# A change to a kernel

A Trainium2 kernel in Tile for eight cores. Each change is traced through the code before it is run; then its result is given, and at the end why.

## The inputs

From the reference program:

~~~python
D_MODEL = 1024
BATCH = 1
SEQ = 512
DEPTH = 1
CTX_LEN = 256
GRID_W = 64
CHUNK = 64
EPS = 1e-6
RET_HEADS = 4
RET_DK = 256
RET_DV = 512
RET_QK = RET_HEADS * RET_DK
RET_V = RET_HEADS * RET_DV
ROPE_THETA = 10000.0
ROPE_FREQS = RET_DK // 4
SSD_INNER = 2 * D_MODEL
SSD_HEADDIM = 64
SSD_HEADS = SSD_INNER // SSD_HEADDIM
SSD_GROUPS = 8
SSD_HPG = SSD_HEADS // SSD_GROUPS
SSD_STATE = 128
SSD_BC = SSD_GROUPS * SSD_STATE
SSD_CONV_W = 5
SSD_CONV_DIM = SSD_INNER + 2 * SSD_BC
SSD_NORM_GROUP = SSD_INNER // SSD_GROUPS
N_BRANCH = 2
IN_SIZES = (RET_QK, RET_QK, RET_V, RET_V, SSD_INNER, SSD_CONV_DIM, 2 * SSD_HEADS, N_BRANCH * D_MODEL)
IN_OFFSETS = tuple(int(o) for o in np.cumsum(IN_SIZES)[:-1])
IN_DIM = int(sum(IN_SIZES))
kernel_name = 'hybrid_retention_ssd_dit_layer'
_first_inputs = setup_float32
~~~

The reference program's inputs, by name, type and shape, before any split over the cores:

~~~text
x: bfloat16 [1, 512, 1024]
c: bfloat16 [1, 1024]
ctx: bfloat16 [1, 256, 1024]
c_ctx: bfloat16 [1024]
w_mod: bfloat16 [1, 1024, 3072]
b_mod: bfloat16 [1, 3072]
norm_pre_w: bfloat16 [1, 1024]
norm_post_w: bfloat16 [1, 1024]
w_in: bfloat16 [1, 1024, 14400]
ret_decay: bfloat16 [1, 2, 4]
ret_gn_w: bfloat16 [1, 2048]
ssd_conv_w: bfloat16 [1, 5, 4096]
ssd_conv_b: bfloat16 [1, 4096]
ssd_dt_bias: bfloat16 [1, 2, 32]
ssd_a_log: bfloat16 [1, 2, 32]
ssd_D: bfloat16 [1, 32]
ssd_norm_w: bfloat16 [1, 2048]
w_ret_o: bfloat16 [1, 2048, 1024]
w_ssd_o: bfloat16 [1, 2048, 1024]
w_out: bfloat16 [1, 1024, 1024]
~~~

## The kernel

This version passes the check below.

~~~python
import numpy as np
import ml_dtypes
import concourse.bass as bass
import concourse.tile as tile
from concourse import mybir
from concourse.kernels.custom_comms.mesh import (
    tile_mesh_allgather_device,
    tile_mesh_alltoall_device,
)
A8 = ("core_a", "core_b", "hbm")
GROUPS = [list(range(8))]
BF = mybir.dt.bfloat16
F32 = mybir.dt.float32
AF = mybir.ActivationFunctionType
ALU = mybir.AluOpType
EPS = 1e-6
def input_shard_spec():
    return {
        "w_mod": (None, None, A8),
        "b_mod": (None, A8),
        "ret_decay": (None, None, ("core_a", "core_b")),
        "ret_gn_w": (None, A8),
        "ssd_dt_bias": (None, None, A8),
        "ssd_a_log": (None, None, A8),
        "ssd_D": (None, A8),
        "ssd_norm_w": (None, A8),
    }
def rope_tables():
    t = np.arange(512)
    inv = 10000.0 ** (-np.arange(64, dtype=np.float64) / 64)
    ang = np.concatenate(
        [np.outer(inv, t // 64), np.outer(inv, t % 64)], axis=0
    )
    return np.concatenate([np.cos(ang), np.sin(ang)], axis=1).astype(ml_dtypes.bfloat16)
def kernel(tc, ins, outs):
    nc = tc.nc
    V, S, G, T, SP = nc.vector, nc.scalar, nc.gpsimd, nc.tensor, nc.sync
    out = outs[0]
    rope_dram = nc.inline_tensor(rope_tables(), name="rope_table")
    pid = nc.partition_id()
    head = pid // 2
    with tc.sbuf_pool(name="sb", bufs=1) as sb, tc.psum_pool(
        name="ps", bufs=1
    ) as pp:
        def sbt(shape, dt, name, bufs=1, tag=None):
            return sb.tile(shape, dt, name=name, tag=tag or name, bufs=bufs)
        def pst(name, dt=F32, cols=512):
            return pp.tile([128, cols], dt, name=name, tag="pj", bufs=5)
        def psx(name, dt=F32, cols=512):
            return pp.tile([128, cols], dt, name=name, tag="px", bufs=3)
        loads = {}
        def gate(load, *after):
            for a in after:
                tc.add_manual_dep(load.ins, a.ins.name, mybir.DependencyInfo(mybir.DependencyClass.Sync, mybir.DependencyReason.DATA), reason="load order")
            return load
        E = mybir.EngineType
        order = tc.manual_schedule(engines={E.PE, E.Activation, E.DVE, E.SP})
        order.__enter__()
        rowsa = sbt([16, 128], BF, "rowsa")
        rowsb = sbt([11, 128], BF, "rowsb")
        rowsc = sbt([12, 128], BF, "rowsc")
        wmod = sbt([128, 8, 384], BF, "wmod", tag="w2")
        xl = sbt([128, 4, 1024], BF, "xl", tag="w0")
        xc = sbt([128, 2, 1024], BF, "xc", tag="zg")
        cwb = sbt([6, 4096], BF, "cwb", tag="w3")
        bcb = sbt([128, 22], BF, "bcb")
        wx = sbt([128, 8, 512], BF, "wx", tag="w1")
        wv = sbt([128, 8, 264], BF, "wv")
        wdt = sbt([128, 8, 64], BF, "wdt")
        xlv = ins["x"][0].rearrange("(a p) d -> p a d", p=128)
        xcv = ins["ctx"][0].rearrange("(a p) d -> p a d", p=128)
        win = ins["w_in"][0].rearrange("(k p) n -> p k n", p=128)
        SP.dma_start(out=rowsa[0:8, :], in_=ins["c"].rearrange("o (a p) -> (o a) p", p=128))
        S.dma_start(out=rowsa[8:16, :], in_=ins["c_ctx"].rearrange("(a p) -> a p", p=128))
        wm1 = SP.dma_start(out=wmod[:], in_=ins["w_mod"][0].rearrange("(k p) n -> p k n", p=128))
        S.dma_start(out=rowsb[0:3, :], in_=ins["b_mod"].rearrange("o (b p) -> (o b) p", p=128))
        SP.dma_start(out=xl[:, 0, :], in_=xlv[:, 0, :])
        S.dma_start(out=rowsb[3:11, :], in_=ins["norm_pre_w"].rearrange("o (a p) -> (o a) p", p=128))
        SP.dma_start(out=xl[:, 1, :], in_=xlv[:, 1, :])
        S.dma_start(out=xl[:, 2, :], in_=xlv[:, 2, :])
        SP.dma_start(out=xl[:, 3, :], in_=xlv[:, 3, :])
        onesf = sbt([128, 128], F32, "onesf")
        V.memset(onesf[:], 1.0)
        idf = sbt([128, 128], F32, "idf")
        warm = sbt([128, 1], F32, "warm")
        S.activation(warm[:], onesf[:, 0:1], AF.Tanh)
        def sel(o, op, sign):
            G.affine_select(out=o[:], in_=onesf[:], pattern=[[-sign, 128]], compare_op=op, fill=0.0, base=0, channel_multiplier=sign)
        sel(idf, ALU.is_equal, 1)
        onesb = sbt([128, 512], BF, "onesb", tag="qkraw0")
        V.memset(onesb[:], 1.0)
        ident = sbt([128, 128], BF, "ident")
        V.tensor_copy(ident[:], idf[:])
        negh = sbt([128, 8], F32, "negh")
        V.memset(negh[:], -0.5)
        epsc = sbt([128, 2], F32, "epsc")
        V.memset(epsc[:, 0:1], EPS)
        V.memset(epsc[:, 1:2], 4 * EPS)
        G.dma_start(out=cwb[0:5, :], in_=ins["ssd_conv_w"][0])
        G.dma_start(out=cwb[5:6, :], in_=ins["ssd_conv_b"][:, :])
        ssq = sbt([128, 2, 6], F32, "ssq")
        sqj = sbt([128, 512], BF, "sqj", tag="ssrc")
        sqj2 = sbt([128, 512], BF, "sqj2", tag="srcv")
        rst = sbt([128, 6], F32, "rst")
        diag = sbt([128, 6, 128], BF, "diag")
        hl = sbt([128, 8, 512], BF, "hl")
        hc = sbt([128, 8, 256], BF, "hc")
        scl = sbt([128, 8, 2], F32, "scl")
        def rows_sq(t):
            src = xl[:, t, :] if t < 4 else xc[:, t - 4, :]
            S.activation(sqj[:], src[:, 0:512], AF.Square, accum_out=ssq[:, 0, t : t + 1])
            V.scalar_tensor_tensor(sqj2[:], src[:, 512:1024], 1.0, src[:, 512:1024], ALU.mult, ALU.mult, accum_out=ssq[:, 1, t : t + 1])
        def rows_pow(a, n):
            V.tensor_tensor(ssq[:, 0, a : a + n], ssq[:, 0, a : a + n], ssq[:, 1, a : a + n], ALU.add)
            S.activation(rst[:, a : a + n], ssq[:, 0, a : a + n], AF.Sqrt, bias=epsc[:, 0:1], scale=1.0 / 1024)
            V.reciprocal(rst[:, a : a + n], rst[:, a : a + n])
        def rows_diag(a, n):
            for t in range(a, a + n):
                V.tensor_scalar(diag[:, t, :], ident[:], rst[:, t : t + 1], None, ALU.mult)
        def htr(d, src, n, o):
            p = psx("phl", F32, 128 * n)
            for t in range(n):
                T.matmul(p[:, 128 * t : 128 * t + 128], src[:, t, 128 * d : 128 * d + 128], diag[:, o + t, :], start=True, stop=True)
            return p
        def hev(d, p, dst, c):
            if d % 2 == 0:
                V.tensor_scalar(dst[:, d, :], p[:], scl[:, d, c : c + 1], modv[:, d, c : c + 1], ALU.mult, ALU.add)
            else:
                S.activation(dst[:, d, :], p[:], AF.Identity, bias=modv[:, d, c : c + 1], scale=scl[:, d, c : c + 1])
        pr1 = psx("pr1", BF, 64)
        T.transpose(pr1[:, 0:16], rowsa[:], ident[0:16, 0:16])
        scb = sbt([128, 2, 8], BF, "scb")
        th = sbt([128, 16], F32, "th")
        S.activation(th[:], pr1[:, 0:16], AF.Tanh, scale=0.5)
        S.activation(warm[:], epsc[:, 0:1], AF.Sqrt)
        V.scalar_tensor_tensor(scb[:].rearrange("p a b -> p (a b)"), th[:], 1.0, pr1[:, 0:16], ALU.add, ALU.mult)
        warmp = pst("warmp")
        def warm_pe(n):
            for i in range(n):
                T.matmul(warmp[:], onesb[:, 0:128], onesb[:], start=True, stop=True)
        warm_pe(5)
        pm = psx("pm", F32, 8)
        for b in range(3):
            for k in range(8):
                T.matmul(pm[:, 2 * b : 2 * b + 2], wmod[:, k, 128 * b : 128 * b + 128], scb[:, :, k], start=(k == 0), stop=(k == 7))
        pr1b = psx("pr1b", BF, 64)
        T.transpose(pr1b[:, 0:11], rowsb[:], ident[0:11, 0:11])
        v1b = sbt([128, 11], F32, "v1b")
        V.tensor_copy(v1b[:], pr1b[:, 0:11])
        mods = sbt([128, 3, 2], F32, "mods")
        warm_pe(11)
        modi = V.scalar_tensor_tensor(mods[:], pm[:, 0:6].rearrange("p (a b) -> p a b", b=2), 0.5, v1b[:, 0:3].unsqueeze(2).to_broadcast([128, 3, 2]), ALU.mult, ALU.add)
        moda = sbt([128, 8, 6], F32, "moda")
        tile_mesh_allgather_device(tc, moda[:], mods[:].rearrange("p a b -> p (a b)"), "R p f -> S p R f", replica_groups=GROUPS, stream="mod")
        modv = moda[:].rearrange("p r (b c) -> p (r b) c", c=2)
        lastsend = [modi]
        modtrig = tc.last_collective.last_trigger
        queue = []
        def load(o, i, depth=2):
            d = SP.dma_start(out=o, in_=i)
            if len(queue) < depth:
                gate(d, lastsend[0])
            else:
                gate(d, queue[-depth])
            queue.append(d)
        for t in range(2):
            gate(SP.dma_start(out=xc[:, t, :], in_=xcv[:, t, :]), wm1)
        load(wx[:, :, 0:256], win[:, :, bass.ds(pid * 256 + 8192, 256)], 4)
        load(wx[:, :, 256:384], win[:, :, bass.ds(pid * 128 + 10240, 128)], 4)
        load(wx[:, :, 384:512], win[:, :, bass.ds(pid * 128 + 11264, 128)], 4)
        SP.dma_start(out=bcb[:, 0:8], in_=ins["ssd_dt_bias"].rearrange("o a b -> (o a b)").partition_broadcast(128))
        SP.dma_start(out=bcb[:, 8:16], in_=ins["ssd_a_log"].rearrange("o a b -> (o a b)").partition_broadcast(128))
        load(wdt[:], win[:, :, 12288:12352], 4)
        load(wv[:, :, 0:256], win[:, :, bass.ds(pid * 256 + 2048, 256)], 4)
        SP.dma_start(out=bcb[:, 16:20], in_=ins["ssd_D"].rearrange("o a -> (o a)").partition_broadcast(128))
        SP.dma_start(out=bcb[:, 20:22], in_=ins["ret_decay"].rearrange("o a b -> (o a b)").partition_broadcast(128))
        wkq = sbt([128, 2, 8, 256], BF, "wkq", tag="w3")
        wk, wq = wkq[:, 0], wkq[:, 1]
        load(wk, win[:, :, bass.ds(head * 256 + 1024, 256)], 4)
        load(wq, win[:, :, bass.ds(head * 256, 256)], 4)
        rope = sbt([128, 1024], BF, "rope", tag="rsrc")
        load(rope[:], rope_dram[:, :], 4)
        wzg = sbt([128, 8, 512], BF, "wzg")
        load(wzg[:, :, 0:256], win[:, :, bass.ds(pid * 256 + 6144, 256)], 4)
        load(wzg[:, :, 256:512], win[:, :, bass.ds(pid * 256 + 4096, 256)], 4)
        SP.dma_start(out=rowsc[0:8, :], in_=ins["norm_post_w"].rearrange("o (a p) -> (o a) p", p=128))
        SP.dma_start(out=rowsc[8:10, :], in_=ins["ret_gn_w"].rearrange("o (a p) -> (o a) p", p=128))
        SP.dma_start(out=rowsc[10:12, :], in_=ins["ssd_norm_w"].rearrange("o (a p) -> (o a) p", p=128))
        wgt = sbt([128, 8, 256], BF, "wgt")
        load(wgt[:, :, 0:128], win[:, :, bass.ds(pid * 128 + 12352, 128)], 4)
        load(wgt[:, :, 128:256], win[:, :, bass.ds(pid * 128 + 13376, 128)], 4)
        wso = sbt([128, 16, 1024], BF, "wso")
        wsov = ins["w_ssd_o"][0].rearrange("(k p) n -> p k n", p=128)
        wrov = ins["w_ret_o"][0].rearrange("(k p) n -> p k n", p=128)
        wov = ins["w_out"][0].rearrange("(k p) n -> p k n", p=128)
        for i in range(8):
            load(wso[:, 2 * i : 2 * i + 2, :], wsov[:, 2 * i : 2 * i + 2, :])
        for t in range(4):
            rows_sq(t)
        rows_pow(0, 4)
        rows_diag(0, 4)
        V.scalar_tensor_tensor(scl[:], modv[:, 8:16, :], 1.0, v1b[:, 3:11].unsqueeze(2).to_broadcast([128, 8, 2]), ALU.add, ALU.mult)
        cwx = sbt([6, 512], BF, "cwx")
        V.tensor_copy(cwx[:, 0:256], cwb[:, bass.ds(pid * 256, 256)])
        V.tensor_copy(cwx[:, 256:384], cwb[:, bass.ds(pid * 128 + 2048, 128)])
        V.tensor_copy(cwx[:, 384:512], cwb[:, bass.ds(pid * 128 + 3072, 128)])
        pxl = [pst(f"pxl{ct}") for ct in range(2)]
        ph = {}
        for d in range(3):
            ph[d] = htr(d, xl, 4, 0)
        for d in range(8):
            hev(d, ph[d], hl, 0)
            for ct in range(2):
                T.matmul(pxl[ct][:], wx[:, d, 128 * ct : 128 * ct + 128], hl[:, d, :], start=(d == 0), stop=(d == 7))
            if d + 3 < 8:
                ph[d + 3] = htr(d + 3, xl, 4, 0)
        mgt = sbt([128, 128], F32, "mgt")
        mlt = sbt([128, 128], F32, "mlt")
        mle = sbt([128, 128], F32, "mle")
        mge = sbt([128, 128], F32, "mge")
        half = sbt([128, 128], F32, "half")
        ui = sbt([128, 896], F32, "ui")
        with tc.issue_after(modtrig.ins):
            sel(mgt, ALU.is_gt, 1)
            sel(mge, ALU.is_ge, 1)
            sel(mlt, ALU.is_gt, -1)
            sel(mle, ALU.is_ge, -1)
            G.memset(half[:], 0.0)
            for a in range(2):
                for b in range(2):
                    G.tensor_copy(half[64 * a : 64 * a + 64, 64 * b : 64 * b + 64], idf[64 * a : 64 * a + 64, 64 * a : 64 * a + 64])
            G.iota(ui[:], pattern=[[1, 896]], base=-384, channel_multiplier=-1, allow_small_or_imprecise_dtypes=True)
        pr2 = psx("pr2", BF, 64)
        for ct in range(4):
            T.transpose(pr2[:, 6 * ct : 6 * ct + 6], cwx[:, 128 * ct : 128 * ct + 128], ident[0:6, 0:6])
        v2 = sbt([128, 4, 6], F32, "v2")
        V.tensor_copy(v2[:].rearrange("p a b -> p (a b)"), pr2[:, 0:24])
        dgw = sbt([128, 20, 128], BF, "dgw", tag="xw")
        for ct in range(4):
            G.tensor_tensor(dgw[:, 5 * ct : 5 * ct + 5, :], ident[:].unsqueeze(1).to_broadcast([128, 5, 128]), v2[:, ct, 0:5].unsqueeze(2).to_broadcast([128, 5, 128]), ALU.mult)
        act = [sbt([128, 768 if ct < 3 else 512], BF, f"act{ct}") for ct in range(4)]
        raws, rawcs = {}, {}
        def xl_mm(ct):
            p = pst("pxl")
            for k in range(8):
                T.matmul(p[:], wx[:, k, 128 * ct : 128 * ct + 128], hl[:, k, :], start=(k == 0), stop=(k == 7))
            return p
        def xl_ev(ct, p):
            raw = sbt([128, 516], BF, f"raw{ct}", 4, tag="raw")
            G.memset(raw[:, 0:2], 0.0)
            G.memset(raw[:, 514:516], 0.0)
            (S.copy if ct % 2 else V.tensor_copy)(raw[:, 2:514], p[:])
            raws[ct] = raw
        def xc_mm(ct):
            p = pst("pxc", F32, 256)
            for k in range(8):
                T.matmul(p[:], wx[:, k, 128 * ct : 128 * ct + 128], hc[:, k, :], start=(k == 0), stop=(k == 7))
            rawc = sbt([128, 260], BF, f"rawc{ct}", 3, tag="rawc")
            G.memset(rawc[:, 0:2], 0.0)
            G.memset(rawc[:, 258:260], 0.0)
            V.tensor_copy(rawc[:, 2:258], p[:])
            rawcs[ct] = rawc
        def conv(ct):
            a, nt = act[ct], (768 if ct < 3 else 512)
            q = pst("pcv")
            for k in range(5):
                T.matmul(q[:], dgw[:, 5 * ct + k, :], raws[ct][:, k : k + 512], start=(k == 0), stop=(k == 4))
            S.activation(a[:, nt - 512 : nt], q[:], AF.Silu, bias=v2[:, ct, 5:6])
        def convc(ct):
            q = pst("pcvc", F32, 256)
            for k in range(5):
                T.matmul(q[:], dgw[:, 5 * ct + k, :], rawcs[ct][:, k : k + 256], start=(k == 0), stop=(k == 4))
            S.activation(act[ct][:, 0:256], q[:], AF.Silu, bias=v2[:, ct, 5:6])
        bcf = sbt([128, 22], F32, "bcf")
        vt = sbt([128, 6, 256], BF, "vt")
        dtr = sbt([128, 6, 8], F32, "dtr")
        def vproj(t):
            p = pst("pv", F32, 264)
            for k in range(8):
                lh = hc[:, k, 128 * t : 128 * t + 128] if t < 2 else hl[:, k, 128 * (t - 2) : 128 * (t - 2) + 128]
                T.matmul(p[:], lh, wv[:, k, :], start=(k == 0), stop=(k == 7))
            S.copy(vt[:, t, :], p[:, 0:256])
            V.tensor_tensor(dtr[:, t, :], p[:, 256:264], bcf[:, 0:8], ALU.add)
        perms = {}
        def perm(w, nm):
            res = []
            for b in range(2):
                o = sbt([128, 8, 128], BF, f"{nm}perm{b}", tag=f"{nm}perm{b}")
                V.tensor_copy(o[:].rearrange("p k (a f) -> p k a f", a=2), w.rearrange("p k (a b f) -> p k b a f", a=2, b=2)[:, :, b])
                res.append(o)
            perms[nm] = res
        rows_sq(4)
        rows_sq(5)
        rows_pow(4, 2)
        p2 = xl_mm(2)
        xl_ev(0, pxl[0])
        xl_ev(1, pxl[1])
        rows_diag(4, 2)
        xl_ev(2, p2)
        V.tensor_copy(bcf[:], bcb[:])
        ph = {}
        for d in range(3):
            ph[d] = htr(d, xc, 2, 4)
        p3 = pst("pxl")
        for d in range(8):
            hev(d, ph[d], hc, 1)
            T.matmul(p3[:], wx[:, d, 384:512], hl[:, d, :], start=(d == 0), stop=(d == 7))
            if d + 3 < 8:
                ph[d + 3] = htr(d + 3, xc, 2, 4)
        V.tensor_copy(wv[:, :, 256:260], wdt[:, :, bass.ds(pid * 4, 4)])
        V.tensor_copy(wv[:, :, 260:264], wdt[:, :, bass.ds(pid * 4 + 32, 4)])
        xl_ev(3, p3)
        vproj(2)
        vproj(3)
        vproj(4)
        vproj(5)
        vproj(0)
        vproj(1)
        perm(wk, "k")
        xc_mm(0)
        xc_mm(1)
        xc_mm(2)
        xs0, xs1, bT, cT = act
        mgtb = sbt([128, 128], BF, "mgtb")
        mltb = sbt([128, 128], BF, "mltb")
        mleb = sbt([128, 128], BF, "mleb")
        mgeb = sbt([128, 128], BF, "mgeb")
        for o, i in ((mgtb, mgt), (mltb, mlt), (mleb, mle), (mgeb, mge)):
            V.tensor_copy(o[:], i[:])
        dgD = sbt([128, 4, 128], BF, "dgD")
        for h in range(4):
            V.tensor_scalar(dgD[:, h, :], ident[:], bcf[:, 16 + h : 17 + h], None, ALU.mult)
        dtf = dtr[:].rearrange("p a b -> p (a b)")
        dt = sbt([128, 6, 8], F32, "dt")
        S.activation(dt[:].rearrange("p a b -> p (a b)"), dtf, AF.Softplus)
        lg = sbt([128, 2], F32, "lg")
        S.activation(lg[:], bcf[:, 20:22], AF.Softplus, scale=-1.0)
        negA = sbt([128, 8], F32, "negA")
        S.activation(negA[:], bcf[:, 8:16], AF.Exp)
        av = sbt([128, 6, 8], F32, "av")
        V.scalar_tensor_tensor(av[:], dt[:], -1.0, negA[:].unsqueeze(1).to_broadcast([128, 6, 8]), ALU.mult, ALU.mult)
        conv(0)
        conv(1)
        pcs = psx("pcs", F32, 144)
        T.matmul(pcs[:, 0:24], mgt[:], av[:, :, 0:4], start=True, stop=True)
        T.matmul(pcs[:, 24:48], mlt[:], av[:, :, 4:8], start=True, stop=True)
        T.matmul(pcs[:, 48:72], mle[:], av[:, :, 0:4], start=True, stop=True)
        T.matmul(pcs[:, 72:96], mge[:], av[:, :, 4:8], start=True, stop=True)
        T.matmul(pcs[:, 96:144], onesf[:], av[:].rearrange("p a b -> p (a b)"), start=True, stop=True)
        ee = sbt([128, 144], F32, "ee")
        S.activation(ee[:], pcs[:], AF.Exp)
        wfb = sbt([128, 6, 2, 4], F32, "wfb")
        eev = ee[:, 0:48].rearrange("p (d c h) -> p c d h", d=2, c=6)
        V.tensor_tensor(wfb[:], eev, dt[:].rearrange("p c (d h) -> p c d h", d=2), ALU.mult)
        eiv = ee[:, 48:96].rearrange("p (d c h) -> p c d h", d=2, c=6)
        etot = ee[:, 96:144].rearrange("p (c d h) -> p c d h", c=6, d=2)
        ddt = sbt([128, 6, 4], F32, "ddt")
        V.tensor_tensor(ddt[:], dt[:, :, 0:4], dt[:, :, 4:8], ALU.subtract)
        nlb = sbt([128, 1], F32, "nlb")
        V.tensor_copy(nlb[:], lg[:, 1:2])
        lnq = -float(np.log(16.0))
        bfc = sbt([128, 3], F32, "bfc")
        V.tensor_scalar(lg[:], lg[:], -1.0, None, ALU.mult)
        V.memset(bfc[:, 2:3], lnq)
        V.tensor_scalar(bfc[:, 0:1], lg[:, 0:1], 256.0, lnq, ALU.mult, ALU.add)
        V.tensor_scalar(bfc[:, 1:2], lg[:, 1:2], 512.0, lnq, ALU.mult, ALU.add)
        tu = sbt([128, 896], F32, "tu")
        tb = sbt([128, 896], F32, "tb")
        V.tensor_scalar(tu[:], ui[:], 0.0, lg[:, 0:1], ALU.max, ALU.mult)
        V.tensor_scalar(tb[:], ui[:], 0.0, nlb[:, 0:1], ALU.min, ALU.mult)
        V.tensor_tensor(tu[:], tu[:], tb[:], ALU.add)
        conv(2)
        conv(3)
        convc(0)
        convc(1)
        convc(2)
        perm(wq, "q")
        mms = {}
        def mmul(c):
            cc = c + 2
            mm = sbt([128, 4, 128], BF, "mm", 4, tag="raw")
            for h in range(4):
                V.tensor_scalar(mm[:, h, :], mleb[:], ddt[:, cc, h : h + 1], dt[:, cc, 4 + h : 5 + h], ALU.mult, ALU.add)
            mms[c] = mm
        for c in range(4):
            mmul(c)
        cos, sin = rope[:, 0:512], rope[:, 512:1024]
        qkraw = {}
        def qk_mm(nm, b):
            p = pst("pqk")
            for k in range(8):
                T.matmul(p[:], perms[nm][b][:, k, :], hl[:, k, :], start=(k == 0), stop=(k == 7))
            r = sbt([128, 512], BF, f"{nm}raw{b}", tag=f"qkraw{b}")
            S.copy(r[:], p[:])
            qkraw[nm, b] = r
        def qk_rope(nm):
            res = []
            for b in range(2):
                o = sbt([128, 512], BF, f"{nm}rot{b}")
                t1 = sbt([128, 512], BF, "ropet", 2)
                t2 = sbt([128, 512], BF, "ropet", 2)
                V.tensor_tensor(t1[:], qkraw[nm, b][:], cos, ALU.mult)
                V.tensor_tensor(t2[:], qkraw[nm, 1 - b][:], sin, ALU.mult)
                V.tensor_tensor(o[:], t1[:], t2[:], ALU.subtract if b == 0 else ALU.add)
                res.append(o)
            return res
        xst = sbt([128, 6, 256], BF, "xst")
        bt = sbt([128, 6, 128], BF, "bt")
        xw = sbt([128, 6, 2, 256], BF, "xw")
        def tok(c):
            p = psx("ptr", BF, 384)
            T.transpose(p[:, 0:128], xs0[:, 128 * c : 128 * c + 128], ident[:])
            T.transpose(p[:, 128:256], xs1[:, 128 * c : 128 * c + 128], ident[:])
            T.transpose(p[:, 256:384], bT[:, 128 * c : 128 * c + 128], ident[:])
            S.copy(xst[:, c, :], p[:, 0:256])
            V.tensor_copy(bt[:, c, :], p[:, 256:384])
        def weigh(c):
            V.tensor_tensor(
                xw[:, c].rearrange("p d (h e) -> p d h e", h=4),
                xst[:, c, :].rearrange("p (h e) -> p h e", h=4).unsqueeze(1).to_broadcast([128, 2, 4, 64]),
                wfb[:, c].unsqueeze(3).to_broadcast([128, 2, 4, 64]),
                ALU.mult,
            )
        qk_mm("k", 0)
        tok(2)
        tok(3)
        qk_mm("k", 1)
        tok(4)
        tok(5)
        weigh(2)
        weigh(3)
        kcx = []
        for b in range(2):
            p = pst("pkc", F32, 256)
            for k in range(8):
                T.matmul(p[:], perms["k"][b][:, k, :], hc[:, k, :], start=(k == 0), stop=(k == 7))
            r = sbt([128, 256], BF, f"kcx{b}")
            S.copy(r[:], p[:])
            kcx.append(r)
        tok(0)
        tok(1)
        weigh(0)
        weigh(1)
        kl = qk_rope("k")
        pS = psx("pS")
        for c in range(4):
            T.matmul(pS[:, 128 * c : 128 * c + 128], bT[:, 256 + 128 * c : 384 + 128 * c], cT[:, 128 * c : 128 * c + 128], start=True, stop=True)
        ssc = sbt([128, 4, 128], BF, "ssc")
        S.copy(ssc[:].rearrange("p c i -> p (c i)"), pS[:])
        pin = [sbt([128, 2, 4, 128], BF, f"pin{i}", tag=f"kperm{i}") for i in range(2)]
        les = {}
        def seg(c):
            cc = c + 2
            rf = sbt([128, 4, 128], BF, "rf", 2)
            rb = sbt([128, 4, 128], BF, "rb", 2)
            G.tensor_tensor(rf[:], mleb[:].unsqueeze(1).to_broadcast([128, 4, 128]), av[:, cc, 0:4].unsqueeze(2).to_broadcast([128, 4, 128]), ALU.mult)
            G.tensor_tensor(rb[:], mgeb[:].unsqueeze(1).to_broadcast([128, 4, 128]), av[:, cc, 4:8].unsqueeze(2).to_broadcast([128, 4, 128]), ALU.mult)
            p = psx("pseg")
            T.matmul(p[:], mgtb[:], rf[:].rearrange("p h i -> p (h i)"), start=True, stop=False)
            T.matmul(p[:], mltb[:], rb[:].rearrange("p h i -> p (h i)"), start=False, stop=True)
            le = sbt([128, 4, 128], BF, "le", 4)
            S.activation(le[:].rearrange("p h i -> p (h i)"), p[:], AF.Exp)
            les[c] = le
        def segmul(c):
            mm = mms[c]
            V.tensor_tensor(mm[:], mm[:], ssc[:, c, :].unsqueeze(1).to_broadcast([128, 4, 128]), ALU.mult)
            V.tensor_tensor(pin[c // 2][:, c % 2], mm[:], les[c][:], ALU.mult)
        st = sbt([128, 4, 2, 256], BF, "st")
        s0 = sbt([128, 2, 256], BF, "s0")
        def contr(c, d):
            p = psx("pct", F32, 256)
            T.matmul(p[:], bt[:, c, :], xw[:, c, d, :], start=True, stop=True)
            return p
        def bch(c, d):
            return etot[:, c, d].unsqueeze(2).to_broadcast([128, 4, 64])
        def hv(ap):
            return ap.rearrange("p (h e) -> p h e", h=4)
        def state0(d):
            p = contr((0, 1)[d], d)
            V.tensor_copy(s0[:, d, :], p[:])
        def step(i, d):
            tgts = [2, 3, 4, 5] if d == 0 else [5, 4, 3, 2]
            c = ([1 - d] + tgts[:3])[i]
            prev = s0[:, d, :] if i == 0 else st[:, tgts[i - 1] - 2, d, :]
            p = contr(c, d)
            tm = sbt([128, 256], BF, "stm", 4)
            V.tensor_tensor(hv(tm[:]), hv(prev), bch(c, d), ALU.mult)
            V.tensor_tensor(st[:, tgts[i] - 2, d, :], tm[:], p[:], ALU.add)
        qk_mm("q", 0)
        seg(0)
        seg(1)
        qk_mm("q", 1)
        seg(2)
        seg(3)
        state0(0)
        state0(1)
        weigh(4)
        weigh(5)
        step(0, 0)
        step(0, 1)
        dl = sbt([128, 896], BF, "dl")
        S.activation(dl[:], tu[:], AF.Exp, bias=bfc[:, 2:3])
        df = sbt([128, 640], F32, "df", tag="tu")
        db = sbt([128, 640], F32, "db", tag="tb")
        S.activation(df[:], ui[:, 256:896], AF.Exp, bias=bfc[:, 0:1], scale=lg[:, 0:1])
        S.activation(db[:], ui[:, 256:896], AF.Exp, bias=bfc[:, 1:2], scale=nlb[:, 0:1])
        dc = sbt([128, 640], BF, "dc")
        zg = sbt([128, 4, 512], BF, "zg")
        def zgproj(t):
            p = pst("pzg")
            for k in range(8):
                T.matmul(p[:], hl[:, k, 128 * t : 128 * t + 128], wzg[:, k, :], start=(k == 0), stop=(k == 7))
            S.activation(zg[:, t, :], p[:], AF.Silu)
        ql = qk_rope("q")
        zgproj(0)
        step(1, 0)
        step(1, 1)
        zgproj(1)
        pr = sbt([128, 6, 512], BF, "pr")
        def score(j):
            p = pst("psc")
            for b in range(2):
                lh = kcx[b][:, 128 * j : 128 * j + 128] if j < 2 else kl[b][:, 128 * (j - 2) : 128 * (j - 2) + 128]
                T.matmul(p[:], lh, ql[b][:], start=(b == 0), stop=(b == 1))
            if j < 2:
                o = 128 - 128 * j
                dec = dc[:, o : o + 512]
            else:
                o = 384 - 128 * (j - 2)
                dec = dl[:, o : o + 512]
            V.tensor_tensor(pr[:, j, :], p[:], dec, ALU.mult)
        for j in (2, 3):
            score(j)
        step(2, 0)
        step(2, 1)
        for j in (4, 5):
            score(j)
        V.tensor_tensor(dc[:], df[:], db[:], ALU.add)
        score(0)
        score(1)
        step(3, 0)
        step(3, 1)
        zgproj(2)
        for c in range(4):
            segmul(c)
        pr1c = psx("pr1c", BF, 64)
        T.transpose(pr1c[:, 0:12], rowsc[:], ident[0:12, 0:12])
        v1c = sbt([128, 12], F32, "v1c")
        V.tensor_copy(v1c[:], pr1c[:, 0:12])
        yr = sbt([128, 4, 256], BF, "yr", tag="tb")
        stt = sbt([128, 8], F32, "stt")
        sj = sbt([128, 256], BF, "sj", 2)
        def pv(i):
            p = psx("ppv", F32, 256)
            for j in range(6):
                T.matmul(p[:], pr[:, j, 128 * i : 128 * i + 128], vt[:, j, :], start=(j == 0), stop=(j == 5))
            S.activation(yr[:, i, :], p[:], AF.Identity, accum_out=stt[:, i : i + 1])
            S.activation(sj[:], p[:], AF.Square, accum_out=stt[:, 4 + i : 5 + i])
        for i in range(4):
            pv(i)
        sta = sbt([128, 8, 8], F32, "sta")
        tile_mesh_allgather_device(tc, sta[:], stt[:], "R p f -> S p R f", replica_groups=GROUPS, stream="stat")
        zgproj(3)
        wro = [sbt([128, 4, 1024], BF, f"wro{i}", tag=f"w{i}") for i in range(4)]
        wo = [sbt([128, 4, 1024], BF, f"wo{i}", tag=("wzg", "hl")[i]) for i in range(2)]
        for i in range(8):
            load(wro[i // 2][:, 2 * (i % 2) : 2 * (i % 2) + 2, :], wrov[:, 2 * i : 2 * i + 2, :])
        xres = sbt([128, 512], BF, "xres")
        for hf in range(2):
            load(xres[64 * hf : 64 * hf + 64, :], ins["x"][0][bass.ds(pid * 64, 64), 512 * hf : 512 * hf + 512])
        for i in range(4):
            load(wo[i // 2][:, 2 * (i % 2) : 2 * (i % 2) + 2, :], wov[:, 2 * i : 2 * i + 2, :])
        gw = sbt([128, 8], BF, "gw")
        V.tensor_tensor(gw[:], modv[:, 16:24, 0], v1c[:, 0:8], ALU.mult)
        pgw = psx("pgw")
        for b in range(8):
            hf = b // 4
            T.matmul(pgw[64 * hf : 64 * hf + 64, 128 * (b % 4) : 128 * (b % 4) + 128], gw[:, b : b + 1].to_broadcast([128, 64]), ident[:], start=True, stop=True)
        gwb = sbt([128, 512], F32, "gwb", tag="qperm0")
        S.copy(gwb[:], pgw[:])
        yz = sbt([128, 4, 256], BF, "yz", tag="tu")
        sq2 = sbt([128, 4], F32, "sq2")
        rs2 = sbt([128, 4], F32, "rs2")
        yis = {}
        def inter(c):
            p = psx("pin_")
            T.matmul(p[:], cT[:, 128 * c : 128 * c + 128], st[:, c].rearrange("p d f -> p (d f)"), start=True, stop=True)
            yi = sbt([128, 2, 256], BF, "yi", 2)
            V.tensor_tensor(
                yi[:].rearrange("p d (h e) -> p d h e", h=4),
                p[:].rearrange("p (d h e) -> p d h e", d=2, h=4),
                eiv[:, c + 2].unsqueeze(3).to_broadcast([128, 2, 4, 64]),
                ALU.mult,
            )
            yis[c] = yi
        def yout(c):
            py = psx("py", F32, 256)
            yi = yis[c]
            for h in range(4):
                hs = slice(64 * h, 64 * h + 64)
                T.matmul(py[:, hs], pin[c // 2][:, c % 2, h, :], xst[:, c + 2, hs], start=(h == 0), stop=False)
                T.matmul(py[:, hs], dgD[:, h, :], xst[:, c + 2, hs], start=False, stop=False)
            T.matmul(py[:], ident[:], yi[:, 0, :], start=False, stop=False)
            T.matmul(py[:], ident[:], yi[:, 1, :], start=False, stop=True)
            V.tensor_tensor(yz[:, c, :], py[:], zg[:, c, 0:256], ALU.mult)
            S.activation(sj[:], yz[:, c, :], AF.Square, accum_out=sq2[:, c : c + 1])
        inter(0)
        inter(1)
        for c in range(4):
            yout(c)
            if c + 2 < 4:
                inter(c + 2)
        V.tensor_scalar(sq2[:], sq2[:], 1.0 / 256, EPS, ALU.mult, ALU.add)
        G.tensor_tensor(rs2[:], sq2[:], negh[:, 0:4], ALU.pow)
        ssrc = sbt([128, 8, 2, 64], BF, "ssrc")
        srcv = sbt([128, 8, 128], BF, "srcv")
        rsrc = sbt([128, 8, 2, 64], BF, "rsrc")
        rrcv = sbt([128, 8, 128], BF, "rrcv", tag="qperm1")
        def transpose_out(y, dst, wcol):
            for kt in range(2):
                p = psx("pto", BF, 512)
                for c in range(4):
                    T.transpose(p[:, 128 * c : 128 * c + 128], y[:, c, 128 * kt : 128 * kt + 128], ident[:])
                pv_, w = p[:].rearrange("p (s t) -> p s t", t=64), v1c[:, 8 + wcol + kt : 9 + wcol + kt]
                if kt == 0:
                    V.tensor_scalar(dst[:, :, kt, :], pv_, w, None, ALU.mult)
                else:
                    S.activation(dst[:, :, kt, :], pv_, AF.Copy, scale=w)
        gsrc = sbt([128, 8, 2, 64], BF, "gsrc")
        grcv = sbt([128, 8, 128], BF, "grcv")
        def gateproj(b):
            p = pst("pgt")
            for k in range(8):
                T.matmul(p[:], wgt[:, k, 128 * b : 128 * b + 128], hl[:, k, :], start=(k == 0), stop=(k == 7))
            S.activation(gsrc[:, :, b, :], p[:].rearrange("p (s t) -> p s t", t=64), AF.Tanh, scale=0.5)
        pst2 = sbt([128, 2, 8], F32, "pst2")
        V.tensor_copy(pst2[:], sta[:, bass.ds(head * 2, 2), :])
        mom = sbt([128, 8], F32, "mom")
        V.tensor_tensor(mom[:], pst2[:, 0, :], pst2[:, 1, :], ALU.add)
        V.tensor_scalar(mom[:], mom[:], 1.0 / 512, None, ALU.mult)
        var = sbt([128, 4], F32, "var")
        V.tensor_tensor(var[:], mom[:, 0:4], mom[:, 0:4], ALU.mult)
        V.scalar_tensor_tensor(var[:], mom[:, 4:8], EPS, var[:], ALU.add, ALU.subtract)
        rs3 = sbt([128, 4], F32, "rs3")
        G.tensor_tensor(rs3[:], var[:], negh[:, 0:4], ALU.pow)
        for c in range(4):
            V.tensor_scalar(yz[:, c, :], yz[:, c, :], rs2[:, c : c + 1], None, ALU.mult)
        gateproj(0)
        transpose_out(yz, ssrc, 2)
        tile_mesh_alltoall_device(tc, srcv[:], ssrc[:].rearrange("p s b t -> p s (b t)"), replica_groups=GROUPS, stream="ssd")
        for i in range(4):
            V.tensor_scalar(yr[:, i, :], yr[:, i, :], mom[:, i : i + 1], rs3[:, i : i + 1], ALU.subtract, ALU.mult)
            V.tensor_tensor(yr[:, i, :], yr[:, i, :], zg[:, i, 256:512], ALU.mult)
        gateproj(1)
        tile_mesh_alltoall_device(tc, grcv[:], gsrc[:].rearrange("p s b t -> p s (b t)"), replica_groups=GROUPS, stream="gate")
        transpose_out(yr, rsrc, 0)
        tile_mesh_alltoall_device(tc, rrcv[:], rsrc[:].rearrange("p s b t -> p s (b t)"), replica_groups=GROUPS, stream="ret")
        gv = grcv[:].rearrange("p r (b t) -> p r b t", b=2)
        def oproj(w, rcv, b, nm, lo, hi, o, p):
            for ct in range(lo, hi):
                for k in range(16):
                    T.matmul(p[:, 64 * ct : 64 * ct + 64], w[k // 4][:, k % 4, 128 * ct : 128 * ct + 128], rcv[:, k // 2, 64 * (k % 2) : 64 * (k % 2) + 64], start=(k == 0), stop=(k == 15))
            V.scalar_tensor_tensor(o[:, lo:hi, :], gv[:, lo:hi, b, :], 1.0, p[:, 64 * lo : 64 * hi].rearrange("p (c t) -> p c t", t=64), ALU.add, ALU.mult)
        os_ = sbt([128, 8, 64], BF, "os_")
        or_ = sbt([128, 8, 64], BF, "or_")
        mg = sbt([128, 8, 64], BF, "mg")
        oproj([wso[:, 4 * i : 4 * i + 4, :] for i in range(4)], srcv, 1, "pos", 0, 8, os_, pst("pos"))
        S.activation(warm[:], epsc[:, 0:1], AF.Sqrt)
        por = [pst("por0"), pst("por1")]
        po = pst("po")
        def wout(lo, hi):
            V.tensor_tensor(mg[:, lo:hi, :], os_[:, lo:hi, :], or_[:, lo:hi, :], ALU.add)
            for ct in range(lo, hi):
                for hf in range(2):
                    T.matmul(po[64 * hf : 64 * hf + 64, :], mg[:, ct, :], wo[ct // 4][:, ct % 4, 512 * hf : 512 * hf + 512], start=(ct == 0), stop=(ct == 7))
        oproj(wro, rrcv, 0, "por", 0, 6, or_, por[0])
        oproj(wro, rrcv, 0, "por", 6, 8, or_, por[1])
        wout(0, 6)
        wout(6, 8)
        so = sbt([128, 1], F32, "so")
        oj = sbt([128, 512], BF, "oj", tag="qkraw0")
        S.activation(oj[:], po[:], AF.Square, accum_out=so[:])
        of = sbt([128, 512], F32, "of", tag="wgt")
        V.tensor_tensor(of[:], po[:], gwb[:], ALU.mult)
        pss = psx("pss", F32, 2)
        T.matmul(pss[:, 0:1], half[:], so[:], start=True, stop=True)
        rs4 = sbt([128, 1], F32, "rs4")
        S.activation(rs4[:], pss[:, 0:1], AF.Sqrt, bias=epsc[:, 1:2], scale=1.0 / 1024)
        V.reciprocal(rs4[:], rs4[:])
        ob = sbt([128, 512], BF, "ob")
        V.scalar_tensor_tensor(ob[:], of[:], rs4[:, 0:1], xres[:], ALU.mult, ALU.add)
        oa = sbt([128, 8, 512], BF, "oa", tag="wso")
        tile_mesh_allgather_device(tc, oa[:], ob[:], "R p f -> S p R f", replica_groups=GROUPS, stream="out")
        ov = out[0].rearrange("(r t) (h c) -> h t r c", t=64, h=2)
        SP.dma_start(out=ov[0], in_=oa[0:64])
        S.dma_start(out=ov[1], in_=oa[64:128])
        order.__exit__(None, None, None)
~~~

## The check

Each version is built for the chip and then run in the instruction-level simulator with its race detector on. The run must end, and the outputs must be finite and agree with the reference within bounds. A version can fail by a data race, a semaphore race, a deadlock, NaN or inf, wrong values, a read of memory that it has not written, or a refusal by the build. The simulator fills memory that was never written with NaN and refuses most reads of bytes that still belong to an earlier tile. Tile gives a tile its slot at its first write; tiles of one tag take their slots in the order in which the code first writes them, while other ready work may be reordered; a deadlock over slots is found when the kernel is built.

## Change 1, to the kernel above

~~~diff
--- before.py
+++ after.py
@@ -3,6 +3,11 @@
 import concourse.bass as bass
 import concourse.tile as tile
 from concourse import mybir
+from concourse.libnrt import (
+    PhysicalAddress,
+    get_dma_mask_from_physical,
+    logical_to_physical_core_id,
+)
 from concourse.kernels.custom_comms.mesh import (
     tile_mesh_allgather_device,
     tile_mesh_alltoall_device,
@@ -690,8 +695,19 @@
         ob = sbt([128, 512], BF, "ob")
         V.scalar_tensor_tensor(ob[:], of[:], rs4[:, 0:1], xres[:], ALU.mult, ALU.add)
         oa = sbt([128, 8, 512], BF, "oa", tag="wso")
-        tile_mesh_allgather_device(tc, oa[:], ob[:], "R p f -> S p R f", replica_groups=GROUPS, stream="out")
+        order.__exit__(None, None, None)
+        with tc.collective(replica_groups=GROUPS, shared_outs=[oa[:]], sems=1, stream="out") as cc:
+            (recv,) = cc.sems
+            for arm in tc.SwitchCoreId([E.Pool]):
+                rank = arm.logical % 8
+                first = logical_to_physical_core_id(arm.logical - rank, arm.node_id_4, trn_type="TRN2")
+                node = [logical_to_physical_core_id(arm.logical - rank + r, arm.node_id_4, trn_type="TRN2") for r in range(8)]
+                masks = [get_dma_mask_from_physical(p, first) for p in node]
+                to = PhysicalAddress.from_phys(first)
+                cc.remote_dma(oa[:, rank, :], ob[:], remote_sem=recv, pid=to.pnc, routing_id=to.rid, dma_engine_mask=masks[rank])
+                if rank == 0:
+                    cc.wait_inc(recv, sum(bin(m).count("1") for m in masks), acquire=[oa[:]])
         ov = out[0].rearrange("(r t) (h c) -> h t r c", t=64, h=2)
-        SP.dma_start(out=ov[0], in_=oa[0:64])
-        S.dma_start(out=ov[1], in_=oa[64:128])
-        order.__exit__(None, None, None)
+        with tc.If(pid == 0):
+            SP.dma_start(out=ov[0], in_=oa[0:64])
+            S.dma_start(out=ov[1], in_=oa[64:128])
~~~

### Trace

1. The diff, in order.
- Hunk 1 adds three imports from `concourse.libnrt`: `PhysicalAddress`, `get_dma_mask_from_physical` and `logical_to_physical_core_id`. It touches no buffer.
- Hunk 2 moves `order.__exit__` ahead of the last collective.
- Hunk 2 replaces the "out" all-gather with a hand-written collective. It has one semaphore `recv`, the shared output `oa` (tag `wso`), the source `ob`, and a switch over core ids on Pool.
- Hunk 2 puts the two output DMAs under `tc.If(pid == 0)`. Tiles, tags, PSUM banks and shapes stay as they were.

2. Names first. `E` is bound by `E = mybir.EngineType` near the top of `kernel`, so `E.Pool` is an attribute of the same enum that gives `E.PE` and `E.SP`. `GROUPS` is `[list(range(8))]`. `pid` is `nc.partition_id()` and is used before in arithmetic such as `pid // 2` and `pid * 256`. Is `pid == 0` a usable condition? `tc.If` takes a comparison of a runtime value, and `pid` is a runtime expression. Whether its equality operator builds a condition is decided outside the printed lines. Nothing printed contradicts it.

3. The moved `order.__exit__`. The engines under manual order were PE, Activation, DVE and SP. Could leaving early let an instruction overtake its producer? What follows the exit is the collective, which reads `ob`, and the two DMAs, which read `oa`. Data dependencies still apply: `V.scalar_tensor_tensor(ob[:], ...)` writes `ob`, and the remote DMA names `ob[:]` as its source. Manual order fixes sequence on a queue and is not what carries those dependencies. The block opened by `order.__enter__()` is closed exactly once, since the old call at the end is removed.

4. Rank arithmetic, run by hand.
- Arm logical 0: `rank` = 0, and `first` is the physical id of logical 0 - 0 = 0. `node` holds the physical ids of logical 0 to 7.
- Arm logical 3: `rank` = 3, 3 - 3 = 0, so `first` and `node` are the same.
- Arm logical 7: `rank` = 7 and the base is 0 again.
- Were there an arm 8, its `rank` would be 0 with base 8, a separate group.

So `to` is rank 0's core in every arm of the group, and the eight arms agree on `masks`.

5. Bytes moved. Each arm sends `ob[:]`, [128, 512] BF, 1024 bytes per partition. The target is `oa[:, rank, :]`, also [128, 512].
- Rank 0 fills bytes 0 to 1023 of the row.
- Rank 3 fills 3072 to 4095.
- Rank 7 fills 7168 to 8191.

The ranges are disjoint and cover all 8192 bytes of `oa`. Dtypes match, so no cast is asked of the DMA. The partition comes from dim 0 on both sides. Rank 0 sends to itself by the same call, so its own column block is written too. No hole remains in `oa` on core 0.

6. The slot. `oa` shares tag `wso`, whose single slot is [128, 16, 1024] BF, 32768 bytes per partition. Its last readers are the matmuls of `oproj([wso[:, 4 * i : 4 * i + 4, :] ...], srcv, 1, "pos", ...)`. Can core 5 write into core 0's `oa` while core 0 still runs those matmuls? On one core `ob` depends on `of`, `po`, `mg` and `os_`, so its own "pos" projection is over, but that says nothing about core 0. The guard has to be the collective's ready handshake. `shared_outs=[oa[:]]` declares the remotely written tile to the collective, and Tile's collectives carry ready signals that their peers wait for. That declaration closes the matter as far as printed code can; the handshake's body is not printed.

7. The semaphore count. The sends carry `remote_sem=recv` and `dma_engine_mask=masks[rank]`; core 0 waits for `sum(bin(m).count("1") for m in masks)`. Does the sum match the increments? The Trainium skill's DMA page says that each participating engine's last descriptor is a strongly ordered +1, landing only after that engine's data. It also says that ordinary DMAs total 16 or a larger multiple of 16, with SWDGE posting from all 16 engines. For a remote DMA with an explicit mask, the Trainium skill does not say what the total is. The code is internally consistent if each masked engine posts one: sender r contributes popcount(`masks[r]`), and the wait is the sum over r = 0 to 7. If each mask had two bits, every sender would give 2 and the wait would be 16. With unequal masks the sum follows them, including the self-send. A fixed 16 per send would break this, so the item stays conditional on the primitive.

8. Can different increments meet the wait early? The waited value is the full total of all eight senders, and `recv` belongs to this collective alone. No partial set reaches a full sum, so the hazard the DMA page describes for in-flight DMAs sharing a semaphore at an intermediate threshold does not arise. Only the complete set satisfies it.

9. Cores 1 to 7 have no `wait_inc`. Does any semaphore there expect one? Every `remote_dma` targets `first`, so `recv` on ranks 1 to 7 gets no increment and needs no wait. A wait there would hang; its absence under `if rank == 0` is what avoids that. `ob` is last written before the send and its tag is not reused, so the send's source cannot be overwritten.

10. Reading `oa`. On core 0, `acquire=[oa[:]]` ties the tile to the wait, and the output DMAs read `oa[0:64]` and `oa[64:128]` afterwards. On cores 1 to 7 `oa` holds no gathered data, but both reads lie inside `tc.If(pid == 0)`, so those cores skip them. No unwritten bytes are read there.

11. The index map. `ov` is `(r t) (h c) -> h t r c`, so `oa[t, r, c]` goes to row 64r + t and `oa[64 + t, r, c]` to the same row in columns 512 and up. `xres` is loaded with rows `pid * 64` and column half `hf` on partitions `64 * hf`, so the layout agrees. Core 0 writes all 512 rows and 1024 columns.

12. The remaining place is `out` on cores 1 to 7. Before, every core wrote the whole of `out`; now only core 0 does. If the check compares each core's own copy, seven copies would be unwritten and hold NaN. If it takes the output from the first core, nothing is missing. No printed line says which; `input_shard_spec` names inputs only and there is no output spec.

13. Weighing. No printed line yields a race, a hang, a bad index or an illegal operand. The riskiest new access is the remote write into core 0's `oa` over the old `wso` slot, closed by `shared_outs=[oa[:]]`; its arrival is closed by `wait_inc` with `acquire=[oa[:]]`. Two conditions stay open: the increment count of a masked remote DMA, and whether the copies of `out` on the other cores are examined. The second is the larger risk and would show as NaN in an output. The forecast is a narrow pass.

Verdict before the run: it passes the check (chance of passing: 56 in 100).

### Result

The version passed the check.

## Why change 1 passed

A near version read memory that it had not written, or went out of bounds:

~~~text
concourse.bass_interp.WorkerFailure: Worker process crashed during simulation: 3 (exit code 1), 4 (exit code 1), 5 (exit code 1), 7 (exit code 1)
Worker 3 raised RuntimeError: Attempt to read data for sbuf tensor oa_1535 (id: 180) accessed memory that's potentially conflicting with
- wso_242 (line 51, id: 41)
(The other workers' errors are in this exception's `raised`, and on stderr.)
~~~

From that version to this one:

~~~diff
--- before.py
+++ after.py
@@ -709,4 +709,5 @@
                     cc.wait_inc(recv, sum(bin(m).count("1") for m in masks), acquire=[oa[:]])
         ov = out[0].rearrange("(r t) (h c) -> h t r c", t=64, h=2)
-        SP.dma_start(out=ov[0], in_=oa[0:64])
-        S.dma_start(out=ov[1], in_=oa[64:128])
+        with tc.If(pid == 0):
+            SP.dma_start(out=ov[0], in_=oa[0:64])
+            S.dma_start(out=ov[1], in_=oa[64:128])
~~~

The fragile place is the final read of `oa`. Every `cc.remote_dma(oa[:, rank, :], ob[:], ...)` is aimed at `to`, the physical core of rank 0. Only core 0 therefore receives the eight blocks of 1024 bytes per partition. On the other seven cores no instruction writes `oa`, whose slot under tag `wso` still holds the weights.

The near version read it there anyway, with `SP.dma_start(out=ov[0], in_=oa[0:64])` and its `S` twin outside any condition. Worker 3 stopped reading `oa_1535` over bytes of `wso_242`. Workers 4, 5 and 7 are also listed, without their pairs; cores 0, 1, 5 and 7 are not listed, and the message does not say why 1, 5 and 7 are missing. The rule comes from the message and the check: most reads of bytes still belonging to an earlier tile are refused, and this one was.

`with tc.If(pid == 0):` puts both reads on the one core where `oa` is filled. There `acquire=[oa[:]]` makes them wait for the count of all eight sends. `wait_inc` itself only declares that count and holds no engine. The earlier kernel was protected by its all-gather, which filled `oa` on every core.

On a chip. No chip run of this version is shown, and a pass in the simulator leaves that open.

The trace in hindsight. The forecast was right. Step 10 decided it: on cores 1 to 7 `oa` holds no gathered data, and both reads sit inside `tc.If(pid == 0)`. Step 9 is inexact: no remote increment reaches `recv` on ranks 1 to 7, but the join after the switch pads it there up to core 0's total, so a read of `oa` after the join does not hang on those cores. Step 13 ranked the remote write as the riskiest access, while the near version failed on the local read.

The pass settles three doubts for the simulator: `pid == 0` is accepted as a condition (step 2), the popcount total agrees with the increments (step 7), and `out` left unwritten on cores 1 to 7 does not fail the check (step 12). Step 6 rested on the handshake behind `shared_outs=[oa[:]]`, which is not printed. Steps 7 and 12 rested on unprinted behaviour too.

To carry over. When an all-gather is replaced by sends to a single core, check that every later read of the gathered tile is confined to that core, because elsewhere the sends do not fill it, and its slot may still hold the previous tile of the tag or memory that was never written.
